# A change to a kernel

A Trainium2 kernel in Tile. Each change is traced through the code before it is run; then its result is given, and at the end why.

## The inputs

From the reference program:

~~~python
D_MODEL = 1024
BATCH = 1
SEQ = 512
DEPTH = 2
CTX_LEN = 256
GRID_W = 64
N_MIXERS = 4
MLP_HIDDEN = 4 * D_MODEL
N_MOD = 6
NORM_EPS = 1e-6
NEG_INF = -1e30
ATTN_HEADS = 16
ATTN_KV_HEADS = 4
ATTN_GROUP = ATTN_HEADS // ATTN_KV_HEADS
HEAD_DIM = D_MODEL // ATTN_HEADS
WINDOW = 128
ATTN_BLOCK = 128
ROPE_BASE = 10000.0
ROPE_AXIS_DIM = HEAD_DIM // 2
ROPE_FREQS = ROPE_AXIS_DIM // 2
GLA_HEADS = 4
GLA_KEY_DIM = D_MODEL // 2
GLA_VAL_DIM = D_MODEL
GLA_DK = GLA_KEY_DIM // GLA_HEADS
GLA_DV = GLA_VAL_DIM // GLA_HEADS
GLA_GATE_RANK = 16
GLA_TAU = 16.0
SCAN_CHUNK = 64
RWKV_HEAD_SIZE = 64
RWKV_HEADS = D_MODEL // RWKV_HEAD_SIZE
RWKV_DECAY_RANK = 64
RWKV_AAA_RANK = 64
RWKV_GATE_RANK = 128
RWKV_LN_EPS = 64e-5
L2_EPS = 1e-12
HGRN_EXPAND = 128
HGRN_HEADS = D_MODEL // HGRN_EXPAND
HGRN_FORGET_DIM = HGRN_HEADS * HGRN_EXPAND
HGRN_IN_DIM = D_MODEL // HGRN_HEADS
N_ATTN_LAYERS = (DEPTH + 3) // N_MIXERS
N_GLA_LAYERS = (DEPTH + 2) // N_MIXERS
DEPTH_2 = 1
CHUNK = 64
def setup_inputs(seed=0):
    out = dict(first_inputs(seed))
    for name, value in second_inputs(seed + 1).items():
        if name != "x":
            out[name + "_2"] = value
    return out
def setup_inputs(seed=0):
    import zlib
    import numpy as np
    out = dict(_drawn_inputs(seed))
    spreads = {}
    factors = {'g_post_mix': 3.098,
     'g_pre_mlp': 3.933,
     'g_post_mlp': 3.417,
     'attn_sink': 8.0,
     'gla_g_norm': 5.267,
     'mix_norm_gain_2': 5.508,
     'b_gate_2': 8.0,
     'q_gain_2': 8.0,
     'k_gain_2': 8.0,
     'rel_bias_2': 7.785,
     'ssm_lambda_re_2': 188.592,
     'ssm_lambda_im_2': 10.226,
     'ssm_log_step_2': 3.302,
     'ssm_b_re_2': 23.326,
     'ssm_b_im_2': 21.641,
     'ssm_c_re_2': 23.464,
     'ssm_c_im_2': 23.508,
     'b_glu_2': 36.629,
     'group_bias_2': 64.0,
     'expert_bias_2': 64.0,
     'ffn_norm_gain_2': 8.0}
    for name, (base, spread) in spreads.items():
        noise = np.random.default_rng([zlib.crc32(name.encode()), seed]).standard_normal(out[name].shape)
        drawn = base * np.exp(spread * noise) if base else spread * noise
        out[name] = jnp.asarray(drawn.astype(out[name].dtype))
    for name, factor in factors.items():
        out[name] = (out[name] * factor).astype(out[name].dtype)
    return out
~~~

## The kernel

This version passes the check below. Parts that the changes do not touch are left out, as marked.

~~~python
import math
from contextlib import ExitStack
import numpy as np
import concourse.bass as bass
import concourse.tile as tile
from concourse import mybir
from concourse.masks import make_identity
F32 = mybir.dt.float32
F32R = mybir.dt.float32r
BF = mybir.dt.bfloat16
I32 = mybir.dt.int32
U32 = mybir.dt.uint32
AF = mybir.ActivationFunctionType
ALU = mybir.AluOpType
AX = mybir.AxisListType
SP = mybir.EngineType.SP
P = 128
D = 1024
KC = 8
L = 512
NCTX = 256
NEG = -1e30
EPS = 1e-6
def _unit_in(w, c=256):
    k, n = w.shape
    return np.ascontiguousarray(
        w.reshape(k // P, P, n // c, c).transpose(2, 1, 0, 3).reshape(n // c, P, -1))
def _unit_out(w):
    k, n = w.shape
    return np.ascontiguousarray(
        w.reshape(k // 256, 2, P, n).transpose(0, 2, 1, 3).reshape(k // 256, P, -1))
def _cols(v):
    return np.ascontiguousarray(v.reshape(-1, P).T)
# ... lines 34 to 47 left out
    def __init__(self):
        self.parts, self.at, self.n = [], {}, 0
    def add(self, name, a):
        a = np.ascontiguousarray(a, np.float32).reshape(P, -1)
        self.at[name] = (self.n, a.shape[1])
        self.parts.append(a)
        self.n += a.shape[1]
    def array(self):
        return np.concatenate(self.parts, axis=1)
# ... lines 57 to 125 left out
class Kern:
    def __init__(self, tc, A, at):
        self.tc, self.nc, self.A, self.at = tc, tc.nc, A, at
        self.stack = ExitStack()
        e = self.stack.enter_context
        self.c = e(tc.tile_pool(name="const", bufs=1))
        self.w = e(tc.tile_pool(name="wstream", bufs=2))
        self.s = None
        self.t = e(tc.tile_pool(name="tiny", bufs=6))
        self.dram = e(tc.tile_pool(name="dram", bufs=1, space=bass.MemoryType.DRAM))
        self.p2 = e(tc.tile_pool(name="ps2", bufs=2, space=bass.MemoryType.PSUM))
        self.p1 = e(tc.tile_pool(name="ps1", bufs=4, space=bass.MemoryType.PSUM))
        nc = self.nc
        self.small = self.c.tile([P, A["small"].shape[1]], F32, name="small")
        nc.sync.dma_start(self.small, A["small"])
        self.ident = self.c.tile([P, P], F32, name="ident")
        make_identity(nc, self.ident)
        self.identb = self.c.tile([P, P], BF, name="identb")
# ... lines 144 to 146 left out
        self.mhalf = self.c.tile([P, 4], F32, name="mhalf")
        nc.vector.memset(self.mhalf, -0.5)
    def right(self, name, bufs=1):
        return self.tc.tile_pool(name=name, bufs=bufs, side=self.sides["right"])
    def left(self, name, bufs=1):
        return self.tc.tile_pool(name=name, bufs=bufs, side=self.sides["left"])
    def opened(self, pool):
        st = ExitStack()
        return st.enter_context(pool), st
    def scratch(self, side="right"):
        st = ExitStack()
        self.s = st.enter_context(self.tc.tile_pool(name="scratch", bufs=1, side=side))
        return st
    def residual(self, ctx):
        lat = self.stack.enter_context(self.left("xl"))
        return [(lat if i < 4 else ctx).tile([P, D], F32, name=self.nm("x")) for i in range(6)]
    def sm(self, name):
        a, n = self.at[name]
        return self.small[:, a:a + n]
    def nm(self, s):
        self.n += 1
        return f"{s}_{self.n}"
    def raw(self, ap, tag="raw"):
        r = self.w.tile([P, 2048], F32, tag=tag, name=self.nm("raw"))
        self.nc.sync.dma_start(r, ap)
        return r
    def unit(self, ap, r=None):
        r = self.raw(ap) if r is None else r
        hi = self.w.tile([P, 2048], F32R, tag="whi", name=self.nm("whi"))
        lo = self.w.tile([P, 2048], F32R, tag="wlo", name=self.nm("wlo"))
        self.nc.scalar.copy(hi, r)
        self.nc.vector.tensor_sub(lo, r, hi.bitcast(F32))
        return hi, lo
    def bank(self):
        return self.p1.tile([P, 512], F32, tag="b", name=self.nm("b"))
    def bank2(self):
        return self.p2.tile([P, 1024], F32, tag="b2", name=self.nm("b2"))
    def tiny(self, n, dt=F32):
        return self.t.tile([P, n], dt, tag=f"t{n}", name=self.nm("t"))
    def mm3(self, out, ah, al, bh, bl, start, stop):
        mm = self.nc.tensor.matmul
        mm(out, ah, bh, start=start, stop=False)
        mm(out, ah, bl, start=False, stop=False)
        mm(out, al, bh, start=False, stop=stop)
    def mm3s(self, outs, ah, al, bhs, bls, start, stop):
        mm = self.nc.tensor.matmul
        for o, b in zip(outs, bhs):
            mm(o, ah, b, start=start, stop=False)
        for o, b in zip(outs, bls):
            mm(o, ah, b, start=False, stop=False)
        for o, b in zip(outs, bhs):
            mm(o, al, b, start=False, stop=stop)
# ... lines 199 to 207 left out
        for _ in range(3):
# ... lines 209 to 212 left out
    def sumsq(self, x, n=D):
        ss = self.tiny(1)
        junk = self.s.tile([P, D], BF, tag="junk", name=self.nm("junk"))
        self.nc.scalar.activation(junk[:, :n], x, AF.Square, accum_out=ss)
        return ss
    def prenorm(self, x, scale, shift, h, col, wide=True):
# ... lines 219 to 221 left out
        xn = self.s.tile([P, D], F32, tag="xn", name=self.nm("xn"))
        nc.vector.tensor_scalar(xn, x, r, None, op0=ALU.mult)
        f = self.s.tile([P, KC, P], F32, tag="h", name=self.nm("h"))
# ... lines 225 to 239 left out
    def postnorm(self, x, y, gate):
        nc = self.nc
        ss2 = self.tiny(2)
        for n, b in enumerate(y):
            junk = self.s.tile([P, D], BF, tag="junk", name=self.nm("junk"))
# ... lines 245 to 248 left out
        for n, b in enumerate(y):
            d = slice(n * 512, n * 512 + 512)
            t = self.s.tile([P, 512], F32, tag="pn", name=self.nm("pn"), bufs=2)
            nc.vector.scalar_tensor_tensor(t, b, r, gate[:, d], op0=ALU.mult, op1=ALU.mult)
            nc.vector.tensor_add(x[:, d], x[:, d], t)
    def mod_init(self):
        nc = self.nc
        self.csil = self.c.tile([P, KC, 32], F32, name="csil")
        nc.vector.memset(self.csil, 0.0)
        nc.scalar.activation(self.csil[:, :, 0:2], self.sm("c").rearrange("p (k b) -> p k b", b=2), AF.Silu)
        self.modT = [self.c.tile([P, 48, 2], F32, name=f"modT{l}") for l in range(2)]
        self.aff = {}
    def mod_half(self, pool, l, m, half, tag="rows", raws=("raw", "raw"), own=None):
        nc = self.nc
        b = self.bank()
        for u in range(2):
            w = self.A[f"w_mod{l}"][4 * m + 2 * half + u]
            if own:
                r = own.tile([P, 2048], F32, tag="mraw", name=self.nm("raw"), bufs=4)
# ... lines 268 to 276 left out
        rows = pool.tile([P, 4, P], F32, tag=tag, name=self.nm("rows"), bufs=1)
# ... lines 278 to 287 left out
    def mod_affine(self, l, which, ks=slice(0, KC)):
        nc = self.nc
        m0 = 0 if which == "mix" else 3
        if (l, which) not in self.aff:
            self.aff[l, which] = [self.c.tile([P, 2, KC], F32, name=self.nm("aff")) for _ in range(2)]
        sc, sh = self.aff[l, which]
        gp = self.sm(f"g_pre_{which}{l}")
        at = lambda m: slice(8 * m + ks.start, 8 * m + ks.stop)
# ... lines 296 to 300 left out
    def mod_gate(self, l, which, b, pool):
        nc = self.nc
        m = 2 if which == "mix" else 5
        v = self.tiny(KC)
        nc.vector.tensor_mul(v, self.modT[l][:, 8 * m:8 * m + 8, b], self.sm(f"g_post_{which}{l}"))
        out = pool.tile([P, D], F32, tag=f"gate{b}", name=self.nm("gate"))
        ps = self.bank2()
        for k in range(KC):
            nc.tensor.matmul(ps[:, k * P:k * P + P], v[:, k:k + 1].to_broadcast([P, P]), self.ident,
                             start=True, stop=True)
        nc.scalar.copy(out, ps)
        return out
    def inproj(self, hs, unit, m, outs, kcs=KC):
        wh, wl = unit
        n = wh.shape[1] // kcs
        for kc in range(kcs):
            c = slice(kc * n + m * P, kc * n + m * P + P)
            self.mm3s(outs, wh[:, c], wl[:, c], [h[0][:, kc, :] for h in hs], [h[1][:, kc, :] for h in hs],
                      kc == 0, kc == kcs - 1)
    def natproj(self, h, t, unit, out, kcs=KC):
        wh, wl = unit
        n = wh.shape[1] // kcs
        d = slice(t * P, t * P + P)
        for kc in range(kcs):
            c = slice(kc * n, kc * n + n)
            self.mm3(out, h[0][:, kc, d], h[1][:, kc, d], wh[:, c], wl[:, c], kc == 0, kc == kcs - 1)
    def pair(self, pool, tag, shape):
        return tuple(pool.tile(shape, F32R, tag=tag + x, name=self.nm(tag)) for x in "hl")
def first_norm(K, h):
    nc, A = K.nc, K.A
    hi, lo = h
    K.mod_init()
    with K.left("start") as sp, K.scratch():
        xT = sp.tile([P, KC, NCTX + L], F32, name="xT")
        xs = []
        for i in range(6):
            xs.append(sp.tile([P, D], F32, tag="xi", name=K.nm("x"), bufs=6))
            nc.sync.dma_start(xs[i], A["ctx"][i] if i < 2 else A["x"][i - 2])
        def turned(i, x):
            r = K.rsqrt(K.sumsq(x), 1, D)
            nc.vector.tensor_scalar(x, x, r, None, op0=ALU.mult)
            b = K.bank2().rearrange("p (k t) -> p k t", k=KC)
            for kc in range(KC):
                nc.tensor.transpose(b[:, kc, :], x[:, kc * P:(kc + 1) * P], K.ident)
            nc.scalar.copy(xT[:, :, i * P:i * P + P], b)
        def affine(kc):
            f = xT[:, kc, :]
            nc.vector.tensor_scalar(f[:, :NCTX], f[:, :NCTX], sc[:, 1, kc:kc + 1], sh[:, 1, kc:kc + 1],
                                    op0=ALU.mult, op1=ALU.add)
            nc.scalar.activation(f[:, NCTX:], f[:, NCTX:], AF.Identity, scale=sc[:, 0, kc:kc + 1],
                                 bias=sh[:, 0, kc:kc + 1])
            nc.scalar.copy(hi[:, kc, :], f)
            nc.vector.tensor_sub(lo[:, kc, :], f, hi[:, kc, :].bitcast(F32))
# ... lines 354 to 366 left out
def layer0_attn(K):
    tc, nc, A = K.tc, K.nc, K.A
    st = ExitStack()
    rp = st.enter_context(K.right("rope"))
    rope = rp.tile([P, 2, L], F32, name="rope")
# ... lines 372 to 377 left out
    with ExitStack() as left:
        qp = left.enter_context(tc.tile_pool(name="qkv", bufs=1))
        Q = [qp.tile([P, NCTX + L], F32R, name=K.nm("Q")) for _ in range(16)]
        KH = [qp.tile([P, NCTX + L], F32R, name=K.nm("KH")) for _ in range(4)]
        KL = [qp.tile([P, NCTX + L], F32R, name=K.nm("KL")) for _ in range(4)]
        V = qp.tile([P, 6, 256], F32, name="v")
        mask = qp.tile([P, 2, P], BF, name="mask")
# ... lines 385 to 389 left out
        sk = qp.tile([P, 3, 16], BF, name="sk")
        sr = qp.tile([P, 16], F32, name="sr")
        sink3 = qp.tile([3, 16], BF, name="sink3")
        one3 = qp.tile([3, P], BF, name="one3")
# ... lines 394 to 401 left out
        with st:
            swap = [(i + 16) % 32 for i in range(32)]
            def qk_chunk(u, m, isq):
                b = K.bank2()
                K.inproj([hc, hl], u, m, [b[:, 0:NCTX], b[:, 512:1024]])
                s = 0.125 if isq else 1.0
                r = rp.tile([P, NCTX + L], F32, tag="r", name=K.nm("r"), bufs=2)
                t = rp.tile([P, L], F32, tag="rt", name=K.nm("rt"), bufs=2)
                nc.scalar.activation(r[:, :NCTX], b[:, :NCTX], AF.Copy, scale=s)
                nc.vector.stream_shuffle(t, b[:, 512:], swap)
                nc.vector.tensor_mul(t, t, rope[:, 1, :])
                nc.vector.scalar_tensor_tensor(r[:, NCTX:], b[:, 512:], s, rope[:, 0, :], op0=ALU.mult, op1=ALU.mult)
                nc.vector.scalar_tensor_tensor(r[:, NCTX:], t, s, r[:, NCTX:], op0=ALU.mult, op1=ALU.add)
                return r
# ... lines 416 to 437 left out
        K.ctx_pool, K.ctx_close = K.opened(K.right("xc"))
        K.opool = ExitStack()
        op = K.opool.enter_context(K.right("oT"))
        oc = op.tile([P, KC, NCTX], F32, name="oTc")
        ol = op.tile([P, KC, L], F32, name="oTl")
        mods = [(0, m, x) for m in (2, 3, 4, 5) for x in range(2)]
        mods += [(1, m, x) for m in (1, 0) for x in range(2)]
        with K.right("att", 2) as ap:
            def scores(qb, j):
# ... lines 447 to 455 left out
                if lat and j % 2 == 0:
                    three = K.w.tile([P, 2048], F32, tag="wlo", name=K.nm("p3"))[:, :1926]
                    three = three.rearrange("p (g n) -> p g n", g=3)
                for g in range(4):
                    h = 4 * j + g
                    S = K.bank2()
# ... lines 462 to 475 left out
                    elif lat or g % 2 == 0:
                        p = ap.tile([P, 642], F32, tag="p", name=K.nm("p"), bufs=10)
# ... lines 478 to 483 left out
                    yield
                done.append((qb, j, pr, den, [2 + w for w in range(w0, w1 + 1)] + [0, 1]))
            def values(*two):
                qb, j, _, _, tiles = two[0]
                nt = len(tiles)
                for _, _, _, den, _ in two:
                    nc.vector.reciprocal(den, den)
                O = K.bank()
                for c, kt in enumerate(tiles):
                    if c % 2 == 0:
                        n_t[0] += n_t[0] > 0
                        if n_t[0] % 3:
                            w = K.w.tile([P, 2048], F32, tag="whi", name=K.nm("pt"))
                        else:
                            w = ap.tile([P, 2048], F32, tag="pt", name=K.nm("pt"), bufs=1)
                    ts = []
                    for i, (_, _, pr, _, _) in enumerate(two):
                        T = K.bank()
                        for g in range(4):
                            nc.tensor.transpose(T[:, g * P:g * P + P], pr[g][:, c * P:c * P + P], K.ident)
                        x = (c % 2 * 2 + i) * 512
                        ts.append(w[:, x:x + 512])
                        if i:
                            nc.vector.tensor_copy(ts[i], T)
# ... lines 508 to 518 left out
                R = K.bank()
# ... lines 520 to 548 left out
def out_full(K, w_units, tiles, finish, side="right", pre=(), cut=KC - 1, loaded=None):
    nc = K.nc
    with K.tc.tile_pool(name="wres", bufs=1, side=K.sides[side]) as wp:
        def split(i, o, t):
            oh = wp.tile([P, KC, P], F32R, tag="oh", name=K.nm("oh"), bufs=2)
            ol = wp.tile([P, KC, P], F32R, tag="ol", name=K.nm("ol"), bufs=2)
            for kcs, x in o if isinstance(o, list) else [(slice(0, KC), o)]:
                nc.scalar.copy(oh[:, kcs], x[:, :, t * P:t * P + P])
                nc.vector.tensor_sub(ol[:, kcs], x[:, :, t * P:t * P + P], oh[:, kcs].bitcast(F32))
            return oh, ol
        us = [pre[u] if pre else K.unit(w_units[u]) for u in range(2)]
        now = split(*tiles[0])
        for u in range(2, 4):
            r = K.raw(w_units[u])
            hi, lo = (wp.tile([P, 2048], F32R, name=K.nm("wr")) for _ in range(2))
            nc.scalar.copy(hi, r)
            nc.vector.tensor_sub(lo, r, hi.bitcast(F32))
            us.append((hi, lo))
        us = [[x.rearrange("p (a b) -> p a b", a=2) for x in u] for u in us]
        if loaded:
            loaded()
        last = None
        for x, (i, _, _) in enumerate(tiles):
            oh, ol = now
            bs = [K.bank(), K.bank()]
            for kc in range(KC):
                wh, wl = us[kc // 2]
                n = [slice(0, 512), slice(512, 1024)]
                K.mm3s(bs, oh[:, kc, :], ol[:, kc, :], [wh[:, kc % 2, x] for x in n],
                       [wl[:, kc % 2, x] for x in n], kc == 0, kc == KC - 1)
                if kc == 0 and x + 1 < len(tiles):
                    now = split(*tiles[x + 1])
                if last and kc == cut:
# ... lines 582 to 584 left out
def mlp(K, l, hs, nts, finish, swap, side, split=False, filler=None):
    tc, nc, A = K.tc, K.nc, K.A
    NB = 16
    ntile = sum(nts)
    where = [(g, t) for g, n in enumerate(nts) for t in range(n)]
    with tc.tile_pool(name="mlp", bufs=1, side=side) as mp, tc.tile_pool(name="mlph", bufs=4, side=side) as hp:
        acc = [mp.tile([P, D], F32, name=K.nm("acc")) for _ in range(ntile)]
        hid = {}
        def first(b):
            u = K.unit(A[f"w_mlp_in{l}"][b])
            hid[b] = []
            for m in range(2):
# ... lines 597 to 604 left out
                for g, c, n, out in parts:
                    hh, hl = (x[:, c:c + n] for x in pairs[g])
                    f = hp.tile([P, nts[g] * P], F32, tag=f"hf{g}", name=K.nm("hf"), bufs=1)[:, :n]
# ... lines 608 to 610 left out
                    nc.vector.tensor_sub(hl, f, hh.bitcast(F32))
                hid[b].append(pairs)
        def second(blocks):
            us = [K.unit(A[f"w_mlp_out{l}"][b]) for b in blocks]
            ks = [(b, m) for b in blocks for m in range(2)]
            for i, (g, t) in enumerate(where):
                d = slice(t * P, t * P + P)
                bs = [K.bank(), K.bank()]
                for x, (b, m) in enumerate(ks):
# ... lines 620 to 622 left out
                    K.mm3s(bs, hh[:, d], hl[:, d], [wh[:, x] for x in n], [wl[:, x] for x in n],
                           x == 0, x == len(ks) - 1)
                for n in range(2):
                    a = acc[i][:, n * 512:n * 512 + 512]
                    if blocks[0] == 0:
                        nc.scalar.copy(a, bs[n])
                    else:
                        nc.vector.tensor_add(a, a, bs[n])
                if blocks[-1] == NB - 1 and i:
                    finish(i - 1, [acc[i - 1][:, :512], acc[i - 1][:, 512:]])
            if blocks[-1] == NB - 1:
                finish(i, [acc[i][:, :512], acc[i][:, 512:]])
        for b in range(NB):
            first(b)
            if 0 < b < NB - 1:
                second([b - 1])
            if filler and b == 1:
                z = hp.tile([P, nts[0] * P], F32, tag="hf0", name=K.nm("hf"), bufs=1)
# ... lines 641 to 644 left out
        swap()
        second([NB - 2, NB - 1])
def layer0(K):
    A = K.A
    oc, ol, w_o = layer0_attn(K)
    X = K.residual(K.ctx_pool)
# ... lines 651 to 655 left out
    pre = lambda i, sc, sh, wide=True: K.prenorm(X[i], sc[:, i // 4], sh[:, i // 4], h[i // 4], i % 4 * P, wide)
    with K.scratch(), K.right("gate") as gp:
        gates = []
        def finish(i, bs):
            if not gates:
                gates.extend(K.mod_gate(0, "mix", b, gp) for b in range(2))
            K.postnorm(X[i], bs, gates[i // 4])
            if i < 4:
                pre(i, sc, sh)
        def loads():
            for i, x in enumerate(X):
                K.nc.sync.dma_start(x, A["x"][i] if i < 4 else A["ctx"][i - 4])
        out_full(K, A["w_o0"], [(i, ol, i) for i in range(4)] + [(4 + i, oc, i) for i in range(2)], finish,
                 pre=w_o, loaded=loads)
    K.opool.close()
    h[1] = K.pair(h_close.enter_context(K.left("h1c")), "hc", [P, KC, NCTX])
    with K.scratch(), K.right("gate") as gp:
        for i in (4, 5):
            pre(i, sc, sh, False)
        gates2 = []
        def swap():
            gates2.extend(K.mod_gate(0, "mlp", b, gp) for b in range(2))
            h_close.close()
            hp, K.h_close = K.opened(K.left("h2l"))
            hcp, K.hc_close = K.opened(K.left("h2c"))
            h[:] = [K.pair(hp, "hl", [P, KC, L]), K.pair(hcp, "hc", [P, KC, NCTX])]
        def finish2(i, y):
            K.postnorm(X[i], y, gates2[i // 4])
            pre(i, sc1, sh1)
        mlp(K, 0, list(h), [4, 2], finish2, swap, "right")
    K.ctx_close.close()
    return X[:4], h
def layer1_mix(K, hl, hc):
    tc, nc, A = K.tc, K.nc, K.A
    v, a, mm = nc.vector, nc.scalar, nc.tensor.matmul
    s = 1.0 / 16.0
    K.opool = ExitStack()
    qk = K.opool.enter_context(K.right("glaqk"))
    zq = qk.tile([P, 4, L], F32, name="zq")
    zk = qk.tile([P, 4, NCTX + L], F32, name="zk")
    st = ExitStack()
    zp = st.enter_context(K.right("gla"))
    zv = zp.tile([P, 6, D], F32, name="zv")
    zd = zp.tile([P, NCTX + L], F32R, name="zd")
    wu = zp.tile([P, 2, 512], F32R, name="wu")
    def v_unit(c):
        u = K.unit(A["gla_in"][4 + c])
        d = slice(c * 256, c * 256 + 256)
        for t in (2, 3, 4, 5, 0, 1):
            b = K.bank()
            K.natproj(hc if t < 2 else hl, t if t < 2 else t - 2, u, b[:, :256])
            a.copy(zv[:, t, d], b[:, :256])
    with K.right("glaw") as wp:
        v_unit(0)
        v_unit(1)
        wf = wp.tile([P, 2, 512], F32, name="wu_f")
        wh = wp.tile([P, 2, 512], F32R, name="wu_h")
        nc.scalar.dma_start(wf, A["gla_up"])
        less = wp.tile([P, 1], F32, name="less")
# ... lines 715 to 723 left out
        wd = [wp.tile([P, KC, 96], t, name=K.nm("wd")) for t in (F32, F32R, F32R)]
# ... lines 725 to 750 left out
    K.hc_close.close()
    pp = st.enter_context(K.right("glap", 2))
    og = pp.tile([P, 4, D], F32, name="og", bufs=1)
    gn = pp.tile([P, 256], F32, name="gla_gn", bufs=1)
    nc.scalar.dma_start(gn, A["gla_gn"][None, :].to_broadcast([P, 256]))
    ones = pp.tile([P, NCTX], F32, name="ones", bufs=1)
    v.memset(ones, 1.0)
    reset = pp.tile([P, L], F32, name="reset", bufs=1)
# ... lines 759 to 761 left out
    def gate_unit(c, u):
        d = slice(c * 256, c * 256 + 256)
        for t in range(4):
            b = K.bank()
            K.natproj(hl, t, u, b[:, :256])
            v.tensor_copy(og[:, t, d], b[:, :256])
    def decays(h):
        out = []
        for d in range(2):
# ... lines 771 to 775 left out
            e = pp.tile([P, NCTX + L], F32, tag="e", name=K.nm("e"), bufs=1)
            g = e
            cu = pp.tile([P, NCTX + L], F32, tag="cu", name=K.nm("cu"), bufs=1)
# ... lines 779 to 784 left out
            m3 = pp.tile([P, 3, 4], F32, tag=f"m3{d}", name=K.nm("m3"), bufs=4)
# ... lines 786 to 798 left out
            q = pp.tile([P, L], F32, tag=f"q{d}", name=K.nm("qd"), bufs=4 - 3 * d)
            k = pp.tile([P, NCTX + L], F32, tag=f"k{d}", name=K.nm("ki"), bufs=4 - 3 * d)
# ... lines 801 to 806 left out
            v.tensor_mul(ko, k, zk[:, h, :])
            out.append((qo, ko, m3))
        return out
    def states(h, dec):
# ... lines 811 to 815 left out
        kc_ = hp.tile([P, 4, P], F32, tag="ktc", name=K.nm("ktc"), bufs=1)
        a.copy(kc_, chunks(b))
        kt = []
        for d in range(2):
            lo, e_lm = (0, 2) if d == 0 else (1, 0)
            ke = hp.tile([P, 3, P], F32, tag=f"ke{d}", name=K.nm("ke"), bufs=1)
# ... lines 822 to 826 left out
            x = hp.tile([P, 3, P], F32, tag=f"kt{d}", name=K.nm("ktl"), bufs=1)
            a.copy(x, chunks(b)[:, :3])
            kt.append((lo, x))
        AT = hp.tile([P, 4, P], F32, tag="AT", name=K.nm("AT"))
        Af, Ab = K.bank(), K.bank()
# ... lines 832 to 843 left out
        S = hp.tile([P, 2, 256], F32, tag="S0", name=K.nm("S"))
        a.copy(S, b.rearrange("p (d x) -> p d x", d=2))
        S = [S[:, 0], S[:, 1]]
        ST = [[None] * 4, [None] * 4]
        for n in range(4):
            if n < 3:
                b = K.bank()
            for d in range(2):
                c = n if d == 0 else 3 - n
                ST[d][c] = S[d]
                if n < 3:
                    mm(half(b, d), kt[d][1][:, c - kt[d][0]], zv[:, 2 + c, vs], start=True, stop=True)
                    S2 = hp.tile([P, 256], F32, tag=f"S{d}{n}", name=K.nm("S"))
# ... lines 857 to 859 left out
        for d in range(2):
            x = chunks(dec[d][0])
            v.tensor_mul(x, x, dec[d][2][:, 2 * d, :, None].to_broadcast([P, 4, P]))
            qs.append(x)
        return AT, ST, qs
    def output(h, AT, ST, qs):
        O = K.bank2()
        ss = K.tiny(4)
        vs = slice(h * 256, h * 256 + 256)
        for c in range(4):
# ... lines 870 to 873 left out
            junk = hp.tile([P, 256], BF, tag="jk", name=K.nm("jk"))
# ... lines 875 to 877 left out
        for c in range(4):
            y = hp.tile([P, 256], F32, tag="y", name=K.nm("y"), bufs=4)
            v.scalar_tensor_tensor(y, O[:, c * 256:c * 256 + 256], r[:, c:c + 1], og[:, c, vs],
                                   op0=ALU.mult, op1=ALU.mult)
            ys.append(y)
        return h, ys
    def turn(h, ys):
        for t, dst in ((0, zq[:, h, :]), (1, zk[:, h, NCTX:])):
            b = K.bank()
            for c in range(4):
                nc.tensor.transpose(b[:, c * P:c * P + P], ys[c][:, t * P:t * P + P], K.ident)
            a.copy(dst, b)
# ... lines 890 to 906 left out
    K.h_close.close()
    hp = st.enter_context(K.right("glah", 2))
    dbl = hp.tile([P, P], F32, name="dbl", bufs=1)
    v.tensor_scalar(dbl, K.ident, 1.0, None, op0=ALU.add)
    upper = hp.tile([P, P], F32, name="upper", bufs=1)
# ... lines 912 to 914 left out
    upi = hp.tile([P, P], I32, name="upi", bufs=1)
    v.tensor_copy(upi, upper)
    S, Y = {}, {}
    for h in range(6):
# ... lines 919 to 927 left out
        for i in range((2, 2, 1, 1, 1, 1)[h]):
            K.mod_half(hp, *mods.pop(0), tag="ktc", raws=(("whi", "wlo"), ("raw", "raw"))[i])
        if 1 <= h < 5:
            Y[h - 1] = output(h - 1, *S[h - 1])
# ... lines 932 to 937 left out
def layer1(K, X, h, ssm):
# ... lines 939 to 941 left out
    h3 = K.pair(hp, "hl", [P, KC, L])
    with K.scratch(), K.right("gate") as gp:
        gates = []
        def finish(i, bs):
            if not gates:
                gates.append(K.mod_gate(1, "mix", 0, gp))
            K.postnorm(X[i], bs, gates[0])
            K.prenorm(X[i], sc[:, 0], sh[:, 0], h3, i * P)
        out_full(K, K.A["w_o1"], [(i, oT, i) for i in range(4)], finish)
    K.opool.close()
    h = []
    with K.scratch(), K.right("gate") as gp:
        gates2 = []
        def swap():
            gates2.append(K.mod_gate(1, "mlp", 0, gp))
            t_close.close()
            h_close.close()
            hp, K.h_close = K.opened(K.left("h4"))
            h.extend(K.pair(hp, "hl", [P, KC, L]))
        def finish2(i, y):
            K.postnorm(X[i], y, gates2[0])
            K.prenorm(X[i], K.sm("mix_gain"), None, h, i * P)
        tp, t_close = K.opened(K.left("ssmt"))
        mlp(K, 1, [h3], [4], finish2, swap, "right", True, ssm.constants(tp))
    return h
class SSM:
    def __init__(self, K):
        self.K = K
        self.w1 = K.dram.tile([P, 2, 16, P], F32, name="ssm_w1")
        self.g = K.dram.tile([P, 2, 16, P], F32, name="ssm_g")
        self.k = K.dram.tile([16, 32, 15, 16], F32, name="ssm_k")
        self.a8 = K.c.tile([P, 2, 2, 16], F32, name="ssm_a8")
    def constants(self, tp):
        K = self.K
        nc, v, a = K.nc, K.nc.vector, K.nc.scalar
        tn = lambda *s: tp.tile([P] + list(s), F32, name=K.nm("st"), bufs=1)
# ... lines 978 to 982 left out
        B = tp.tile([P, 2, 16, 16], F32, name="ssm_b", bufs=1)
        C = tp.tile([P, 2, 16, 16], F32, name="ssm_c", bufs=1)
# ... lines 985 to 987 left out
        ki = tp.tile([P, 16], I32, name="ssm_ki", bufs=1)
        PR, PI = tn(9, 16), tn(9, 16)
# ... lines 990 to 997 left out
        def wrap(z):
            for cmp, s in ((ALU.is_gt, 1.0), (ALU.is_lt, -1.0)):
                v.tensor_scalar(t, z, s * math.pi, -s * 2 * math.pi, op0=cmp, op1=ALU.mult)
                add(z, z, t)
            v.tensor_scalar(z, z, 3.1415925, -3.1415925, op0=ALU.min, op1=ALU.max)
# ... lines 1003 to 1050 left out
        QR, QI = tn(8, 16), tn(8, 16)
# ... lines 1052 to 1058 left out
        W = w[:, :, 0:8]
        for part in range(2):
            F = tp.tile([P, 16, 8, 16], F32, tag="ssm_F", name=K.nm("F"), bufs=1)
# ... lines 1062 to 1066 left out
            for q in range(4):
# ... lines 1068 to 1070 left out
                f = tp.tile([P, 4, P], F32, tag="ssm_w", name=K.nm("w1"), bufs=2)
# ... lines 1072 to 1075 left out
        G = tn(2, 16, 9, 16)
# ... lines 1077 to 1090 left out
        bd = tp.tile([P, 2, 16, 32], F32, tag="ssm_F", name="ssm_bd", bufs=1)
# ... lines 1092 to 1102 left out
        kk = tp.tile([P, 4, P], F32, tag="ssm_w", name="ssm_kk", bufs=2)
        a.copy(kk, b.rearrange("p (q x) -> p q x", q=4))
        same = tn(16)
# ... lines 1106 to 1116 left out
    def inputs(self, zp, sp, u_rows):
        K = self.K
        nc, v, a = K.nc, K.nc.vector, K.nc.scalar
        ur = u_rows.rearrange("(j t) f -> j t f", t=8)
        UT = self.UT = zp.tile([P, 32, 64], F32, name="ssm_ut")
        Z = self.Z = zp.tile([P, 65, 2, 16], F32, name="ssm_z")
        v.memset(Z[:, 0], 0.0)
        for q in range(4):
            U = sp.tile([64, 8, P], F32, tag="ssm_u", name=K.nm("U"), bufs=1)
            nc.gpsimd.dma_start(U, ur[:, :, q * P:q * P + P])
            Ug = sp.tile([64, 8, 8, 16], F32, tag="ssm_ug", name=K.nm("Ug"), bufs=1)
# ... lines 1128 to 1132 left out
        for q in range(2):
            for part in range(2):
                w = sp.tile([P, 8, P], F32, tag="ssm_w1", name=K.nm("w1"), bufs=2)
# ... lines 1136 to 1142 left out
    def states(self, zp):
        v, Z = self.K.nc.vector, self.Z
        for j in range(1, 63):
            w = zp.tile([P, 2, 2, 16], F32, tag="ssm_t", name=self.K.nm("t"), bufs=2)
            v.tensor_mul(w, Z[:, j, :, None, :].to_broadcast([P, 2, 2, 16]), self.a8)
            v.tensor_add(Z[:, j + 1], Z[:, j + 1], w[:, 0])
            v.tensor_add(Z[:, j + 1], Z[:, j + 1], w[:, 1])
    def load(self, sp):
        nc = self.K.nc
        self.G = sp.tile([P, 2, 16, 2, P], F32, name="ssm_g2", bufs=1)
        self.W3 = sp.tile([P, 32, P], F32, name="ssm_w3", bufs=1)
        for part in range(2):
            for g in range(2):
                s = slice(64 * g, 64 * g + 64)
                nc.gpsimd.memset(self.G[s, part, :, 1 - g], 0.0)
                nc.sync.dma_start(self.G[s, part, :, g], self.g[s, part])
        for t in range(8):
            nc.sync.dma_start(self.W3[16 * t:16 * t + 16].rearrange("p g (t c) -> p g t c", t=8),
                              self.k[:, :, 7 - t:15 - t, :])
    def outputs(self, sp, Q, zT):
        K, Z, UT, G, W3 = self.K, self.Z, self.UT, self.G, self.W3
# ... lines 1164 to 1175 left out
        Y = sp.tile([P, 8, P], F32, tag="ssm_y", name=K.nm("Y"))
# ... lines 1177 to 1183 left out
def block2_mix(K, X, hl, ssm, out):
    tc, nc, A = K.tc, K.nc, K.A
    v = nc.vector
    u_d = K.dram.tile([512, 512], F32, name="u_rows")
    W = A["w_in2"]
    g_d = K.dram.tile([16, P, L], F32, name="gates_d")
    lo_, hi_ = slice(0, 64), slice(64, 128)
    with ExitStack() as left:
        yp = left.enter_context(K.left("b2y"))
        ya = K.pair(yp, "ya", [P, 4, L])
        zT = yp.tile([P, 4, L], F32, name="zT")
        sz, sz_close = K.opened(K.left("b2s"))
        zp, z_close = K.opened(K.left("b2"))
        qT = zp.tile([P, 4, L], F32, name="qT2")
        kT = zp.tile([P, 4, L], F32, name="kT2")
        V = zp.tile([P, 4, 512], F32, name="v2")
        with K.right("b2t", 2) as pp, K.right("b2i") as ip:
            qg = pp.tile([P, 64], F32, name="qg", bufs=1)
            v.tensor_scalar(qg, K.sm("q_gain"), 0.125, None, op0=ALU.mult)
            def u_unit(c):
                w = K.unit(W[c])
                for t in range(4):
                    b = K.bank()
                    K.natproj(hl, t, w, b[:, :256])
                    u = pp.tile([P, 256], F32, tag="u", name=K.nm("u"))
                    nc.scalar.copy(u, b[:, :256])
                    nc.gpsimd.dma_start(u_d[t * P:t * P + P, (c - 6) * 256:(c - 5) * 256], u)
            def qk_unit(c):
                w = K.unit(W[c])
                raw = pp.tile([P, 4, 4, 64], F32, tag="qr", name=K.nm("qr"))
                ss = K.tiny(16)
                for t in range(4):
# ... lines 1216 to 1219 left out
                    sq = pp.tile([P, 4, 64], F32, tag="sq", name=K.nm("sq"))
# ... lines 1221 to 1223 left out
            def qk_norm(c, raw, ss):
                r = K.rsqrt(ss, 16, 64)
                r3 = raw.rearrange("p t h d -> p (t h) d")
                v.tensor_mul(r3, r3, r[:, :, None].to_broadcast([P, 16, 64]))
                gn = qg if c < 2 else K.sm("k_gain")
                v.tensor_mul(r3, r3, gn[:, None, :].to_broadcast([P, 16, 64]))
                b = K.bank2().rearrange("p (m t) -> p m t", m=2)
                for m in range(2):
                    for t in range(4):
                        nc.tensor.transpose(b[:, m, t * P:t * P + P],
                                            raw[:, t, 2 * m:2 * m + 2].rearrange("p h d -> p (h d)"), K.ident)
                nc.scalar.copy((qT if c < 2 else kT)[:, 2 * (c % 2):2 * (c % 2) + 2, :], b)
            def v_unit(c):
                w = K.unit(W[c])
                d = slice((c - 4) * 256, (c - 3) * 256)
                for t in range(4):
                    b = K.bank()
                    K.natproj(hl, t, w, b[:, :256])
                    nc.scalar.copy(V[:, t, d], b[:, :256])
# ... lines 1243 to 1258 left out
        def gate_unit(c):
            w = K.unit(W[8 + c])
            for m in range(2):
                b = K.bank()
                K.inproj([hl], w, m, [b])
                gt = gpool.tile([P, L], F32, tag="g", name=K.nm("g"))
                nc.scalar.copy(gt, b)
                nc.gpsimd.dma_start(g_d[2 * c + m], gt)
                yield
        with K.right("at2", 2) as ap:
            def scores(h):
                TB = ap.tile([P, 512], F32, tag="tb", name=K.nm("tb"))
                nc.sync.dma_start(TB, A["rel"][h])
                nc.gpsimd.memset(TB[0:64, 448:512], NEG)
                s, o = (lo_, hi_) if h % 2 == 0 else (hi_, lo_)
                Q, KH, KL = (ap.tile([P, L], F32R, tag=x, name=K.nm(x), bufs=1) for x in ("Q2", "KH2", "KL2"))
# ... lines 1275 to 1282 left out
                for qt in range(4):
# ... lines 1284 to 1286 left out
                    S = Sb[:, qt % 2 * 512:qt % 2 * 512 + 512]
# ... lines 1288 to 1290 left out
                    sc = ap.tile([P, L], F32, tag="s", name=K.nm("s"))
# ... lines 1292 to 1295 left out
                    p = ap.tile([P, n], F32, tag=f"p{qt}", name=K.nm("p"), bufs=3)
                    nc.scalar.activation(p, sc[:, :n], AF.Exp, bias=nm, accum_out=den[:, qt:qt + 1])
                    pr.append(p)
                    yield
                done.append((h, pr, den))
            def values(*two):
                for h, pr, den in two:
# ... lines 1303 to 1305 left out
                O = K.bank()
                for kt in range(4):
                    d = slice(kt * P, 512)
                    pt = ap.tile([P, 2, 512], F32, tag="pt", name=K.nm("pt"))
                    for i, (h, pr, _) in enumerate(two):
                        T = K.bank()
# ... lines 1312 to 1325 left out
            def gates(c0, c1):
                for c in range(c0, c1):
                    yield from gate_unit(c)
# ... lines 1329 to 1346 left out
        K.opool = ExitStack()
        op = K.opool.enter_context(K.right("mT"))
        mT = op.tile([P, KC, L], F32, name="mT")
        gs = left.enter_context(K.right("gload", 4))
        def branch(w, y, m, f, row):
            b = K.bank()
            K.inproj([y], w, m, [b], kcs=4)
            g = gs.tile([P, L], F32, tag="g", name=K.nm("g"))
            nc.sync.dma_start(g, g_d[row])
            nc.scalar.activation(g, g, AF.Sigmoid, bias=bg[:, row:row + 1])
            return b, g
# ... lines 1358 to 1366 left out
        sz_close.close()
        ys = K.pair(left.enter_context(K.left("b2o")), "ys", [P, 4, L])
        with K.left("ssmz", 2) as sp:
            z = K.pair(sp, "z", [P, 4, L])
# ... lines 1371 to 1373 left out
            for f in range(4):
                b = K.bank()
                K.inproj([z], wg, f, [b], kcs=4)
                g = sp.tile([P, L], F32, tag="gl", name=K.nm("gl"))
# ... lines 1378 to 1389 left out
    def fin(i, bs):
        for n in range(2):
            d = slice(n * 512, n * 512 + 512)
            v.tensor_add(X[i][:, d], X[i][:, d], bs[n])
        if i == 0:
            for n in range(moe.NA):
                moe.fetch(n // 3, n % 3)
        moe.row(X[i], i)
# ... lines 1398 to 1400 left out
class Moe:
    CAP = 128
    EXTRA, MOST = 3, 7
    def __init__(self, K, out):
        self.K, self.out = K, out
        nc, v, gp = K.nc, K.nc.vector, K.nc.gpsimd
        CAP, MOST = self.CAP, self.MOST
        self.st = ExitStack()
        self.mp = self.st.enter_context(K.left("moe"))
        self.wp = self.st.enter_context(K.left("moew"))
        self.xp = self.st.enter_context(K.left("moex", 2))
        self.h_d = K.dram.tile([L, D], F32, name="h_rows")
        self.more = None
        one = self.one
        self.slots = one("slots", [P, P], BF)
        gp.iota(self.slots, pattern=[[1, P]], base=0, channel_multiplier=0, allow_small_or_imprecise_dtypes=True)
# ... lines 1417 to 1427 left out
        self.before = one("before", [P, P], BF)
        gp.memset(self.before, 1.0)
        gp.affine_select(self.before, self.before, pattern=[[1, P]], compare_op=ALU.is_gt, fill=0.0, base=0,
                         channel_multiplier=-1)
# ... lines 1432 to 1441 left out
        self.raws = {}
        self.n = self.nhi = 0
    NA, NB = 5, 5
    def one(self, name, shape, dt=F32):
        return self.mp.tile(shape, dt, name=name)
    def fetch(self, e, u, src=None, after=None):
        i = self.n % (self.NA + self.NB + 2)
        pool, bufs = (self.wp, self.NA) if i < self.NA else (self.K.w, 2) if i < self.NA + 2 else (self.more, self.NB)
        r = pool.tile([P, 2048], F32, tag="raw", name=self.K.nm("raw"), bufs=bufs)
        if after is not None:
            self.K.nc.vector.tensor_copy(r[:, 0:1], after)
        self.K.nc.sync.dma_start(r, self.K.A["w_e"][e, u] if src is None else src)
        self.raws[e, u] = r
        self.n += 1
    def row(self, x, t):
        K = self.K
        nc, v = K.nc, K.nc.vector
        d = slice(t * P, t * P + P)
        xT = self.xp.tile([P, KC, P], F32R, tag="xl", name=K.nm("xT")).bitcast(F32)
        b = K.bank2().rearrange("p (k t) -> p k t", k=KC)
        for k in range(KC):
            nc.tensor.transpose(b[:, k, :], x[:, k * P:k * P + P], K.ident)
        nc.scalar.copy(xT, b)
        ss = K.tiny(1)
        junk = self.xp.tile([P, D], BF, tag="junk", name=K.nm("junk"), bufs=1)
        nc.scalar.activation(junk, x, AF.Square, accum_out=ss)
        r = K.rsqrt(ss, 1, D)
        b = K.bank()
        for k in range(KC):
            nc.tensor.matmul(b[:, :20], xT[:, k, :], self.wr[:, k, :], start=k == 0, stop=k == KC - 1)
        v.scalar_tensor_tensor(self.lg[:, t, :], b[:, :20], r, K.sm("r_bias"), op0=ALU.mult, op1=ALU.add)
        h = self.xp.tile([P, KC, P], F32R, tag="xh", name=K.nm("h")).bitcast(F32).rearrange("p k t -> p (k t)")
        v.scalar_tensor_tensor(h, x, r, self.gain, op0=ALU.mult, op1=ALU.mult)
        nc.gpsimd.dma_start(self.h_d[d, :], h)
        nc.gpsimd.dma_start(self.out[d, :], x)
        self.last_h = h
    def route(self):
        K, one = self.K, self.one
        nc, v, a = K.nc, K.nc.vector, K.nc.scalar
        CAP, MOST = self.CAP, self.MOST
# ... lines 1482 to 1484 left out
        def softmax_num(x, e):
            v.tensor_reduce(m4, x, axis=AX.X, op=ALU.max)
            v.tensor_sub(e, x, bc(m4))
            a.activation(e, e, AF.Exp)
        def first_max(x, oh):
            v.tensor_reduce(m4, x, axis=AX.X, op=ALU.max)
            v.tensor_tensor(oh, x, bc(m4), op=ALU.is_equal)
            v.tensor_mul(oh, oh, self.pref[:, None, :].to_broadcast([P, 4, 4]))
            v.tensor_reduce(s4, oh, axis=AX.X, op=ALU.max)
            v.tensor_tensor(oh, oh, bc(s4), op=ALU.is_equal)
# ... lines 1495 to 1512 left out
        E = E4.rearrange("p x t e -> p (x t) e")
# ... lines 1514 to 1532 left out
        def placed(name, at, which, n, values):
# ... lines 1534 to 1537 left out
            for i, (parts, out, add) in enumerate(values):
                m = one(f"{name}{i}", [P, len(parts), 8, n], BF)
                for j, q in enumerate(parts):
                    v.tensor_mul(m[:, j], which, q[:, :, None].to_broadcast([P, 8, n]))
                d = o[:, i * n:i * n + n]
                for k in range(8):
                    for j in range(len(parts)):
                        nc.tensor.matmul(d, oh[:, k, :], m[:, j, k, :], start=k + j == 0, stop=k + j == 6 + len(parts))
                v.tensor_scalar(out, d, add, None, op0=ALU.add)
                yield
        N = 16 + MOST
        self.tab, self.wts = one("tab", [P, N], I32), one("wts", [P, N])
        w3 = one("w3", [P, 3, 8], BF)
        ids = [self.ids[:, j] for j in range(2)], self.tab, float(L)
        ws = [w3[:, j] for j in range(3)], self.wts, 0.0
        main = placed("oh", rank, E, 16, [(p, o[:, :16], a) for p, o, a in (ids, ws)])
# ... lines 1554 to 1599 left out
        yield from placed("ohx", q, which, MOST, [(p, o[:, 16:], a) for p, o, a in (ids, ws)])
    def gather(self, s, xe):
        at = bass.IndirectOffsetOnAxis(ap=self.tab[:, s:s + 1], axis=0)
        self.K.nc.gpsimd.indirect_dma_start(out=xe, out_offset=None, in_=self.h_d, in_offset=at, bounds_check=L - 1,
                                            oob_is_err=False)
        return xe, at
    def rows_in(self, pool, xe):
        K = self.K
        nc = K.nc
        x = K.pair(self.xp, "x", [P, KC, P])
        b = K.bank2().rearrange("p (k t) -> p k t", k=KC)
        for k in range(KC):
            nc.tensor.transpose(b[:, k, :], xe[:, k * P:k * P + P], K.ident)
        nc.scalar.copy(x[0], b)
        nc.vector.tensor_sub(x[1], b, x[0].bitcast(F32))
        return x
    def split(self, r):
        K = self.K
        pool = self.more if self.nhi % 3 == 2 else K.w
        self.nhi += 1
        hi, lo = (pool.tile([P, 2048], F32R, tag=t, name=K.nm(t)) for t in ("whi", "wlo"))
        K.nc.scalar.copy(hi, r)
        K.nc.vector.tensor_sub(lo, r, hi.bitcast(F32))
        return hi, lo
    def hidden(self, pool, x, unit, w, between=None):
        K = self.K
        b = K.bank()
        for k in range(KC):
            if k % 4 == 0:
                wh, wl = unit(k // 4)
            if k == 4 and between:
                between()
            c = slice((k % 4) * 512, (k % 4) * 512 + 512)
            K.mm3(b, x[0][:, k, :], x[1][:, k, :], wh[:, c], wl[:, c], k == 0, k == KC - 1)
        g = pool.tile([P, 256], F32, tag="g", name=K.nm("g"))
        K.nc.scalar.activation(g, b[:, :256], AF.Silu)
        K.nc.vector.scalar_tensor_tensor(g, g, w, b[:, 256:], op0=ALU.mult, op1=ALU.mult)
        return g
    def turn(self, pool, g):
        K = self.K
        b = K.bank()
        for k in range(2):
            K.nc.tensor.transpose(b[:, k * P:k * P + P], g[:, k * P:k * P + P], K.ident)
        gg = K.pair(pool, "g", [P, 2, P])
        bv = b[:, :256].rearrange("p (k t) -> p k t", k=2)
        K.nc.scalar.copy(gg[0], bv)
        K.nc.vector.tensor_sub(gg[1], bv, gg[0].bitcast(F32))
        return gg
    def down(self, g, unit, y, at):
        K = self.K
        b = K.bank2()
        bs = [b[:, :512], b[:, 512:]]
        wh, wl = unit(2)
        for k in range(2):
            n = [slice(k * D, k * D + 512), slice(k * D + 512, k * D + D)]
            K.mm3s(bs, g[0][:, k, :], g[1][:, k, :], [wh[:, x] for x in n], [wl[:, x] for x in n], k == 0, k == 1)
        K.nc.scalar.copy(y, b)
        K.nc.gpsimd.indirect_dma_start(out=self.out, out_offset=at, in_=y, in_offset=None, compute_op=ALU.add,
                                       bounds_check=L - 1, oob_is_err=False)
    def finish(self, X):
        K = self.K
        nc, tc, A = K.nc, K.tc, K.A
        EXTRA, MOST = self.EXTRA, self.MOST
        N = 16 + EXTRA
        mo = ExitStack()
        self.more = mo.enter_context(K.right("moer"))
        pool = mo.enter_context(K.right("moep", 2))
        XE = X[:2] + [self.xp.tile([P, KC, P], F32R, tag="xl", name=K.nm("xe")).bitcast(F32).rearrange("p k t -> p (k t)")]
        Y = X[2:]
        A3 = len(XE)
        r = self.route()
        n0, n1, n2 = self.NA + 2, self.NA + 5, self.NA + self.NB + 2
        for i in range(self.NA, n1):
            self.fetch(i // 3, i % 3, after=self.last_h[:, 0:1] if i >= n0 else None)
        next(r)
        for x in XE:
            nc.gpsimd.memset(x, 0.0)
        tab = {s: self.gather(s, XE[s]) for s in range(A3)}
        for _ in r:
            pass
        regs = {}
        for i in range(self.n, 3 * N):
            e, u = i // 3, i % 3
            src = None
            if e >= 16:
                if e not in regs:
                    regs[e] = nc.values_load(self.xe_i[0:1, e - 16:e - 15], engines=(SP,), min_val=0, max_val=15)
                src = A["w_e"][bass.ds(regs[e], 1), u].rearrange("o p x -> (o p) x")
            self.fetch(e, u, src, XE[0][:, 0:1] if i < n2 else None)
        unit = lambda e: lambda u: self.split(self.raws[e, u])
        x = {0: self.rows_in(pool, tab[0][0])}
        g = {}
        for e in range(N + 1):
            if e < N:
                if e + A3 < N:
                    tab[e + A3] = self.gather(e + A3, XE[e % A3])
                def rows():
                    x[e + 1] = self.rows_in(pool, tab[e + 1][0])
                g[e] = self.hidden(pool, x[e], unit(e), self.wts[:, e:e + 1], rows if e + 1 < N else None)
            if e:
                self.down(g[e - 1], unit(e - 1), Y[e % 2], tab[e - 1][1])
# ... lines 1701 to 1703 left out
        with tc.If(n_x > EXTRA):
            for s in range(EXTRA, MOST):
                e = nc.values_load(self.xe_i[0:1, s:s + 1], engines=(SP,), min_val=0, max_val=15)
                src = A["w_e"][bass.ds(e, 1)]
                unit = lambda u: K.unit(src[:, u].rearrange("o p x -> (o p) x"))
                t = self.gather(16 + s, XE[0])
                w = self.wts[:, 16 + s:17 + s]
                g = self.turn(pool, self.hidden(pool, self.rows_in(pool, t[0]), unit, w))
                self.down(g, unit, Y[0], t[1])
        mo.close()
        self.st.close()
def program(tc, A, at, out):
    K = Kern(tc, A, at)
    X, h = layer0(K)
    ssm = SSM(K)
    h = layer1(K, X, h, ssm)
    K.sides = {"left": "right", "right": "left"}
    block2_mix(K, X, h, ssm, out).finish(X)
    K.stack.close()
def kernel(**inputs):
    import concourse.bacc as _bacc
    from concourse.bass_utils import run_bass_kernel_spmd as _run
    laid, at = prep(inputs)
    nc = _bacc.Bacc("TRN2", target_bir_lowering=False, num_devices=1)
    arrays, A = {}, {}
    for name, a in laid.items():
        a = np.ascontiguousarray(a)
        arrays[f"in_{name}_dram"] = a
        A[name] = nc.dram_tensor(f"in_{name}_dram", a.shape, mybir.dt.from_np(a.dtype), kind="ExternalInput").ap()
    out = nc.dram_tensor("out_0_dram", (L, D), F32, kind="ExternalOutput").ap()
# ... lines 1734 to 1738 left out
~~~

## The check

Each version is built for the chip and then run in the instruction-level simulator with its race detector on. The run must end, and the outputs must be finite and agree with the reference within bounds. A version can fail by a data race, a semaphore race, a deadlock, NaN or inf, wrong values, a read of memory that it has not written, or a refusal by the build. The simulator fills memory that was never written with NaN and refuses most reads of bytes that still belong to an earlier tile. Tile gives a tile its slot at its first write; tiles of one tag take their slots in the order in which the code first writes them, while other ready work may be reordered; a deadlock over slots is found when the kernel is built.

## Change 1, to the kernel above

~~~diff
--- before.py
+++ after.py
@@ -1664,8 +1664,9 @@
         mo = ExitStack()
         self.more = mo.enter_context(K.right("moer"))
         pool = mo.enter_context(K.right("moep", 2))
-        XE = X[:2] + [self.xp.tile([P, KC, P], F32R, tag="xl", name=K.nm("xe")).bitcast(F32).rearrange("p k t -> p (k t)")]
-        Y = X[2:]
+        B = X[:4] + [self.xp.tile([P, KC, P], F32R, tag=t, name=K.nm("xy")).bitcast(F32).rearrange("p k t -> p (k t)")
+                     for t in ("xl", "xl", "xh", "xh")]
+        XE, Y = B[:3], B[3:]
         A3 = len(XE)
         r = self.route()
         n0, n1, n2 = self.NA + 2, self.NA + 5, self.NA + self.NB + 2
@@ -1697,7 +1698,7 @@
                     x[e + 1] = self.rows_in(pool, tab[e + 1][0])
                 g[e] = self.hidden(pool, x[e], unit(e), self.wts[:, e:e + 1], rows if e + 1 < N else None)
             if e:
-                self.down(g[e - 1], unit(e - 1), Y[e % 2], tab[e - 1][1])
+                self.down(g[e - 1], unit(e - 1), Y[e % len(Y)], tab[e - 1][1])
             if e < N:
                 g[e] = self.turn(pool, g[e])
         n_x = nc.values_load(self.xe_i[0:1, MOST:MOST + 1], min_val=0, max_val=MOST)
~~~

### Trace

1. The diff, hunk by hunk.
 - Hunk 1 builds `B` from `X[:4]` plus four `self.xp` tiles, tags `"xl"`, `"xl"`, `"xh"`, `"xh"`, each bitcast to F32 and flattened to [P, 1024]. `XE = B[:3]` and `Y = B[3:]`. `A3 = len(XE)` stays 3.
 - Hunk 2 indexes `Y[e % len(Y)]` in place of `Y[e % 2]`.

2. Names and shapes. `layer0` returns `X[:4]`, so `B` has 4 + 4 = 8 entries. `XE` is X0, X1, X2. `Y` is X3, xl-a, xl-b, xh-a, xh-b, so `len(Y)` is 5. A [P, 8, 128] F32R tile bitcast to F32 and flattened is [P, 1024], the shape that `K.nc.scalar.copy(y, b)` and the scatter take. ScalarE may write SBUF, and a DMA may read it. These operands are legal.

3. X2 as a gather target. `for x in XE: nc.gpsimd.memset(x, 0.0)` now covers X2, and the gather of slot 2 writes it. Could the old residual in X2 still be needed? Its readers are `moe.row` (transposes, Square, the product and `nc.gpsimd.dma_start(self.out[d, :], x)`), all emitted earlier, and Tile orders the memset after them. Rows skipped by the bounds check read zero, from the memset. This closes.

4. The xp pool. `self.xp = self.st.enter_context(K.left("moex", 2))` gives two slots per tag, and none of the `xl` or `xh` allocations shown overrides that. Who else uses the tags? `rows_in` has `x = K.pair(self.xp, "x", [P, KC, P])`, and `pair` forms `tag=tag + x` for `"hl"`, that is `xh` and `xl`. So every expert's activation halves share these slots with the new Y tiles. No space is added, since the tags and tile sizes existed already.

5. Lifetimes. With EXTRA = 3, N = 19 and the loop runs e = 0..19. `down` at e writes Y[e % 5]: xl-a at e = 1, 6, 11, 16; xl-b at 2, 7, 12, 17; xh-a at 3, 8, 13, 18; xh-b at 4, 9, 14, 19. A slot is released only after all accessors of the tile, so xl-a is held from its first write until the scatter at e = 16, and xl-b until e = 17. Taking the slot at first write means that the `tile()` calls ahead of the loop hold nothing yet.

6. First writes of tag `xl`, in code order after the `row` tiles: x0 before the loop; x1 in `rows` at e = 0; x2 at e = 1; xl-a in `down` at e = 1; x3 at e = 2; xl-b in `down` at e = 2; x4 at e = 3.
 - x0 and x1 take the two slots. x2 takes x0's after `hidden(0)`, and xl-a takes x1's after `hidden(1)`.
 - x3 at e = 2: the slots hold x2 and xl-a. Does `rows`, called at k = 4 inside `hidden(2)`, block here? The split of unit 1 precedes `between()`, and the matmuls for k = 4..7 do not need x3. x2 is released and x3 takes its slot. This closes.

7. xl-b at e = 2: the slots hold xl-a and x3. Its write `K.nc.scalar.copy(y, b)` waits for the last read of x3, in `hidden(3)`, which is emitted later. Can `hidden(3)` run first? Ready work may be reordered; its splits use other tags, and its `K.bank()` comes from another pool. If it cannot pass the copy, the cycle is already here. If it can, x3 is released and xl-b takes that slot.

8. x4 at e = 3: the slots now hold xl-a and xl-b. `nc.vector.tensor_sub(x[1], b, x[0].bitcast(F32))` in `rows_in` needs a third. xl-a is released after the `down` at e = 16, which reads `g[15]`, and already its use at e = 6 needs `g[5]`. `hidden(5)` needs x5, whose `xl` half is first written after x4's. xl-b's use at e = 7 needs `g[6]` likewise. x4 waits for a release that waits for x4. Could x4 overtake xl-b? First writes of one tag keep code order, and reversing it would only leave xl-b and x5 in the same position one trip later.

9. Tag `xh` would meet the same end: xh-a from e = 3 and xh-b from e = 4 would occupy both slots while x5 and later halves need one. It comes after the `xl` cycle.

10. Before the change only `XE[2]` sat in `xl`, leaving one slot for each x in turn, and `xh` had both, which agrees with the passing version. Parts of `finish` and `route` are left out; those lines cannot add slots to the tags printed here.

11. Weighing. The slot cycle on `xl` holds on every schedule, and the build meets it before any value is computed. No other fault precedes it. The forecast is a deadlock over slots, found at build time.

Verdict before the run: it deadlocks (chance of passing: 3 in 100).

### Result

The version deadlocked.

~~~text
DeadlockException: Deadlock detected!
Tile raw_2842_17689 (needed by I-17690, InstDMACopy from kernel.py::1453) is waiting for a slot of tag 'raw' of pool 'wstream' (bufs=2); all of that tag's slots are held by raw_2830_17665, raw_2831_17667.
Tile whi_2946_18171 (needed by I-18173, InstTensorCopy from kernel.py::1621) is waiting for a slot of tag 'whi' of pool 'moer' (bufs=1); all of that tag's slots are held by whi_2931_18091.
Tile x_2921_18032 (needed by I-18043, InstTensorTensor from kernel.py::1614) is waiting for a slot of tag 'xl' of pool 'moex' (bufs=2); all of that tag's slots are held by xy_2811_17406, xy_2812_17407.
Tile raw_2839_17683 (needed by I-17684, InstDMACopy from kernel.py::1453) is waiting for a slot of tag 'raw' of pool 'moew' (bufs=5); all of that tag's slots are held by raw_2827_17659, raw_2828_17661, raw_2829_17663, raw_2837_17679, raw_2838_17681.
Tile x_2935_18111 (needed by I-18122, InstTensorCopy from kernel.py::1613) is waiting for a slot of tag 'xh' of pool 'moex' (bufs=2); all of that tag's slots are held by x_2920_18031, xy_2813_17408.
Tile whi_2948_18187 (needed by I-18189, InstTensorCopy from kernel.py::1621) is waiting for a slot of tag 'whi' of pool 'wstream' (bufs=2); all of that tag's slots are held by whi_2933_18107, whi_2940_18140.
Tile b2_2939_18139 (needed by I-18144, InstMatmult from kernel.py::194) is waiting for a slot of tag 'b2' of pool 'ps2' (bufs=2); all of that tag's slots are held by b2_2922_18033, b2_2937_18113.
Tile raw_2844_17693 (needed by I-17694, InstDMACopy from kernel.py::1453) is waiting for a slot of tag 'raw' of pool 'moer' (bufs=5); all of that tag's slots are held by raw_2832_17669, raw_2833_17671, raw_2834_17673, raw_2835_17675, raw_2836_17677.
If the tiles on a line above must be live at the same time, raise bufs= for their tag or give some of them another tag.
  line 1735, in kernel: with tile.TileContext(nc, schedule_with_timeline_sim=True) as tc:
~~~

## Trying a fix

Step 8 found it: x_2921_18032 waits for tag 'xl' of 'moex' (bufs=2), held by xy_2811_17406 and xy_2812_17407. On 'xh', step 9's tag, x_2935_18111 meets x_2920_18031 and xy_2813_17408. A repair must leave each tag one slot for the activation halves.

~~~diff
--- before.py
+++ after.py
@@ -1666,5 +1666,5 @@
         pool = mo.enter_context(K.right("moep", 2))
         B = X[:4] + [self.xp.tile([P, KC, P], F32R, tag=t, name=K.nm("xy")).bitcast(F32).rearrange("p k t -> p (k t)")
-                     for t in ("xl", "xl", "xh", "xh")]
+                     for t in ("xl", "xh")]
         XE, Y = B[:3], B[3:]
         A3 = len(XE)
~~~

B now has six tiles, so XE stays X0 to X2 and Y holds three: X3, one xl and one xh. Each tag keeps a slot that passes from x[e] to x[e + 1] once hidden(e) ends; its matmuls need nothing from the next pair. No space is added. The new risk is xh's single turning slot, but xl already worked that way in the passing version. Left-out lines and schedule-dependent faults remain a small risk. Chance of passing: 88 in 100.

The patched version passed the check.

The pass confirms that one turning slot per tag, `xl` and `xh`, is enough; the patched version was not run on a chip. The patch cures the fault for the check. It gives up two of the five output buffers in `Y` and an overlap on `xh`, where the next pair's half now waits for `hidden(e)` to end. X2 as a gather target stays. The two tags were mended together, so neither is proven alone.

## Why change 1 failed

The rule is that a slot is released only after the last accessor of its tile, and that first writes of one tag keep code order; both come from the stated behaviour of Tile. Buffers reused through the loop therefore keep their slots from the other tiles of the tag until their last use. Before the change one such buffer sat in `xl` and none in `xh`, so every later `rows_in` still found a slot.

On a chip. The build stops while the instructions are being ordered, so no program exists and nothing reaches a chip.

The trace in hindsight. Step 8 decided it. Step 9 is false in detail: "while x5 and later halves need one". x5's `xh` half is written in `rows` at e = 4, before xh-b in `down` at e = 4, so on `xh` alone x6 would be the first starved; x5 waits in the message only because x4's half, x_2920, is never released. Step 7 left open whether `hidden(3)` could pass the copy; xy_2812 holding a slot settles that it did. Step 3's "read zero, from the memset" holds only for the first gather into each buffer: the memsets stand ahead of the loop, so in a later gather a skipped row keeps what was there before, which has no bearing on the deadlock.

To carry over. When long-lived buffers are drawn from a pool tag that a loop also allocates from, count the slots held from each buffer's first write to its last use. Where that last use depends on later loop tiles of the tag, check that as many slots remain as those tiles must hold at one time; here one is enough.
